# A change to a kernel

A Trainium2 kernel in Tile. Each change is traced through the code before it is run; then its result is given, and at the end why.

## The inputs

From the reference program:

~~~python
D_MODEL = 1024
BATCH = 1
SEQ = 256
DEPTH = 2
CTX_LEN = 256
GRID_W = 64
N_HEADS = 8
QK_NOPE_DIM = 128
QK_ROPE_DIM = 64
V_HEAD_DIM = 128
Q_LORA_RANK = 256
KV_LORA_RANK = 256
ROPE_BASE = 10000.0
Q_BLOCK = 128
MLA_SCALE = (QK_NOPE_DIM + QK_ROPE_DIM) ** -0.5
MLA_WIDTH = N_HEADS * V_HEAD_DIM
S5_WIDTH = 1024
S5_GROUP = 16
S5_GROUPS = S5_WIDTH // S5_GROUP
S5_STATE = 64
DT_MIN = 1e-3
DT_MAX = 1e-1
D_FF = 2816
FFN_RESIDUAL_WEIGHT = 0.5
N_ADA = 9
EPS = 1e-6
IN_SPLITS = (Q_LORA_RANK, KV_LORA_RANK, QK_ROPE_DIM, S5_WIDTH, D_MODEL)
IN_COLS = Q_LORA_RANK + KV_LORA_RANK + QK_ROPE_DIM + S5_WIDTH + 2 * D_MODEL
kernel_name = "hybrid_mla_s5_macaron_dit"
~~~

The reference program's inputs, by name, type and shape:

~~~text
x: float32 [1, 256, 1024]
c: float32 [1, 1024]
ctx: float32 [1, 256, 1024]
c_ctx: float32 [1024]
ada_w: float32 [2, 1024, 9216]
ada_b: float32 [2, 9216]
norm_pre: float32 [2, 3, 1024]
norm_post: float32 [2, 3, 1024]
ffn_w_gate: float32 [2, 2, 1024, 2816]
ffn_w_up: float32 [2, 2, 1024, 2816]
ffn_w_down: float32 [2, 2, 2816, 1024]
w_in: float32 [2, 1024, 3648]
q_norm: float32 [2, 256]
w_uq: float32 [2, 256, 1536]
kv_norm: float32 [2, 256]
w_ukv: float32 [2, 256, 2048]
w_o_mla: float32 [2, 1024, 1024]
s5_a_re: float32 [2, 2, 64, 64]
s5_a_im: float32 [2, 2, 64, 64]
s5_log_dt: float32 [2, 2, 64]
s5_b_re: float32 [2, 2, 64, 64, 16]
s5_b_im: float32 [2, 2, 64, 64, 16]
s5_c_re: float32 [2, 2, 64, 16, 64]
s5_c_im: float32 [2, 2, 64, 16, 64]
s5_d: float32 [2, 1024]
glu_w: float32 [2, 1024, 1024]
glu_b: float32 [2, 1024]
w_o_s5: float32 [2, 1024, 1024]
w_out: float32 [2, 1024, 1024]
~~~

## The kernel

This version passes the check below. Parts that the changes do not touch are left out, as marked.

~~~python
from contextlib import ExitStack
import numpy as np
import concourse.bass as bass
import concourse.tile as tile
from concourse import mybir
F32 = mybir.dt.float32
F32R = mybir.dt.float32r
I32 = mybir.dt.int32
AF = mybir.ActivationFunctionType
ALU = mybir.AluOpType
PSUM = bass.MemoryType.PSUM
DRAM = bass.MemoryType.DRAM
L = 2
# ... lines 14 to 25 stand in the diff
    return bass.AP(tensor=a.tensor, offset=a.offset + extra, ap=[list(a.ap[0])] + [list(d) for d in dims])
def _f(t):
    return t.bitcast(F32)
# ... lines 29 to 35 left out
        lead = segs[i][:1] if i < len(segs) - 1 else segs[i]
# ... lines 37 to 41 left out
class Trunk:
    def __init__(self, tc, ctx, io):
# ... lines 44 to 50 left out
        self.wp = pool("weights")
# ... lines 52 to 58 stand in the diff
        self.n += 1
        return f"{p}{self.n}"
# ... lines 61 to 68 stand in the diff
        return self.pp.tile([128, 512], F32, name=self.name("acc"), tag="acc", bufs=3)
    def aux(self):
# ... lines 71 to 78 stand in the diff
            while f[0] <= self.now:
                try:
                    d = next(f[2])
                except StopIteration:
                    self.fillers.remove(f)
                    break
# ... lines 85 to 140 stand in the diff
        nc.tensor.matmul(out, hi, rl, start=False, stop=False, skip_group_check=shared)
        nc.tensor.matmul(out, lo, rh, start=False, stop=stop, skip_group_check=shared)
# ... lines 143 to 145 left out
    def split(self, src, n=512, hi=None, lo=None, scale=None):
        hi = self.blk(n, F32R, "hi") if hi is None else hi
        lo = self.blk(n, F32R, "lo") if lo is None else lo
        self.nc.scalar.activation(hi, src, AF.Copy)
        self.nc.vector.tensor_tensor(lo, src, _f(hi), op=ALU.subtract)
        return hi, lo
    def part(self, t, h):
        if t.shape[-1] == 256:
            return t.rearrange("p (s k) -> p s k", s=8)
# ... lines 155 to 170 stand in the diff
        nc.vector.tensor_tensor(w, y, y, op=ALU.mult)
        nc.vector.tensor_tensor(w, w, v, op=ALU.mult)
# ... lines 173 to 203 stand in the diff
        tiles = {}
        nxt = 0
        def load(upto):
# ... lines 207 to 213 stand in the diff
                nxt += 1
        tail = []
        def finish(l, m, h, row):
            tp = self.aux()[:, 0:128]
            nc.tensor.transpose(tp, row, self.ident)
            c = m * 8 + h * 4
            nc.vector.tensor_tensor(_ap(self.mods[l], c * 2, [[2, 4], [1, 2]]), _ap(tp, 0, [[32, 4], [1, 2]]),
                                    _ap(self.adab, l * 72 + c, [[1, 4], [0, 2]]), op=ALU.add)
# ... lines 222 to 231 stand in the diff
                                 w[:, j * 128:(j + 1) * 128], start=False, stop=False, skip_group_check=True)
# ... lines 233 to 239 stand in the diff
        yield
# ... lines 241 to 244 left out
        while not all(self.have.get((l, m)) for m in (3 * s, 3 * s + 1)):
            next(self.ada)
        A = self.const([128, 16], name="cA")
# ... lines 248 to 253 left out
    def make_gcoef(self, l, s, weight):
# ... lines 255 to 257 left out
        G = self.const([128, 16], name="cG")
        g = self.npost[:, (l * 3 + s) * 8:(l * 3 + s) * 8 + 8].unsqueeze(2).to_broadcast([128, 8, 2])
        v = self.modv(l, 3 * s + 2).rearrange("p (b r) -> p b r", r=2)
        o = G.rearrange("p (b r) -> p b r", r=2)
# ... lines 262 to 275 stand in the diff
                for j in range(LEAD):
                    if len(ws) == j:
                        ws.append(self.wget())
# ... lines 279 to 285 stand in the diff
        for _ in range(n):
            if next(self.ada, 0) == 0:
                return
# ... lines 289 to 291 left out
        nc.vector.tensor_tensor(sg, sg, pu, op=ALU.mult)
        nc.scalar.activation(out[0], sg, AF.Copy)
        nc.vector.tensor_tensor(out[1], sg, _f(out[0]), op=ALU.subtract)
    def ffn(self, l, f, xonly, nrm, nxt):
# ... lines 296 to 302 left out
        def evac(h, j, bank):
            if j not in g:
# ... lines 305 to 316 stand in the diff
                pg, pu_ = self.acc()[:, 0:n], self.acc()[:, 0:n]
# ... lines 318 to 344 left out
        for h in ((1,) if xonly else (0, 1)):
            u = 0
            for ob in range(NB):
                po = self.acc()[:, 0:256]
                for k in range(len(seg)):
                    if u // 8 == len(ws):
                        ws.append(self.wget())
                    rhs = tuple(self.part(t, h) for t in g[seg[k]])
                    self.mm3(po, ws[u // 8], u % 8, rhs, k == 0, k == len(seg) - 1)
# ... lines 354 to 365 stand in the diff
        xo = last
        n = 256 if xo else 512
# ... lines 368 to 375 left out
        s5 = self.s5_run(l, xo)
# ... lines 377 to 382 left out
        def evac(hf, j, bank):
            for i in range(2):
                b = 2 * j + i
                if hf == 0:
                    ut[b] = self.blk(name="u")
# ... lines 388 to 399 stand in the diff
        for b in range(LEAD, NB):
# ... lines 401 to 407 left out
        def lora(rhs, nn, gcol, r0):
            raw = []
            for b in range(2):
                w = self.wget()
                p = self.acc()
                self.gemm(p[:, 0:nn], w, rhs)
# ... lines 414 to 431 stand in the diff
        fq = lora(hx if xo else hp, n, self.qn, 0)
# ... lines 433 to 457 left out
        self.drain(s5)
# ... lines 459 to 473 left out
        m1 = []
# ... lines 475 to 519 left out
        whole = NB if xo else 4
        for b in range(whole):
# ... lines 522 to 544 stand in the diff
        p = self.aux()[:, 0:256]
# ... lines 546 to 550 left out
    def attention(self, l, xo, cq, ckv, krh, krl):
# ... lines 552 to 573 left out
        def project_kv(g):
# ... lines 575 to 581 left out
            for tp in range(2):
                p = self.acc()
                for i in range(2):
                    t = tp * 2 + i
                    out = p[:, i * 256:(i + 1) * 256]
# ... lines 587 to 593 stand in the diff
                vv.append(self.split(p))
# ... lines 595 to 671 left out
    def cmul(self, ore, oim, are, aim, bre, bim, tmp):
        v = self.nc.vector.tensor_tensor
        v(ore, are, bre, op=ALU.mult)
        v(tmp[0], aim, bim, op=ALU.mult)
        v(ore, ore, tmp[0], op=ALU.subtract)
        v(oim, are, bim, op=ALU.mult)
        v(tmp[1], aim, bre, op=ALU.mult)
        v(oim, oim, tmp[1], op=ALU.add)
    def s5_tables(self, l):
# ... lines 681 to 691 stand in the diff
        v.tensor_tensor(x, are, ldt, op=ALU.mult)
# ... lines 693 to 703 left out
        v.tensor_scalar(tw.bitcast(I32), kf, 127.0, 8388608.0, op0=ALU.add, op1=ALU.mult)
# ... lines 705 to 728 left out
        cs, nr, ni, f1, f2, inv = kf, r, q, u, u2, s
        v.tensor_scalar(cs, omc, -1.0, 1.0, op0=ALU.mult, op1=ALU.add)
        v.tensor_tensor(nr, em, cs, op=ALU.mult)
        v.tensor_tensor(nr, nr, omc, op=ALU.subtract)
        v.tensor_tensor(ni, ex, sn, op=ALU.mult)
        v.tensor_tensor(inv, are, are, op=ALU.mult)
# ... lines 735 to 738 left out
        v.tensor_tensor(f1, nr, are, op=ALU.mult)
# ... lines 740 to 742 left out
        v.tensor_tensor(f2, ni, are, op=ALU.mult)
        v.tensor_tensor(tw, nr, aim, op=ALU.mult)
# ... lines 745 to 750 left out
        A = slice(0, 64)
        r8 = self.s5c["r8"]
# ... lines 753 to 759 stand in the diff
            pc.append(ph[:, 64 * i:64 * i + 64])
            ps.append(ph2[:, 64 * i:64 * i + 64])
            v.tensor_tensor(w, ps[i], ps[i], op=ALU.mult)
            v.tensor_scalar(pc[i + 1], w, -2.0, 1.0, op0=ALU.mult, op1=ALU.add)
# ... lines 764 to 771 stand in the diff
            for m, (a, b) in zip((1, 2, 4), cols):
                bb = [t.unsqueeze(2).to_broadcast([128, 64, m]) for t in (a, b)]
# ... lines 774 to 776 left out
        E = {}
        E["lo"] = ladder([(pc[3 + i], ps[3 + i]) for i in range(3)])
        yield
# ... lines 780 to 786 stand in the diff
# ... lines 787 to 791 left out
            for m in (1, 2, 4):
                k = min(m, 8 - i0 - m)
                bb = [t[:, :, i0 + m - 1:i0 + m].to_broadcast([128, 64, k]) for t in (Rv, Iv)]
                o = slice(i0 + m, i0 + m + k)
# ... lines 796 to 812 stand in the diff
        g1, g2 = self.s5c["g1"], self.s5c["g2"]
        v.tensor_copy(g1, f1[:, B])
# ... lines 815 to 817 left out
    def s5_build(self, l):
# ... lines 819 to 822 left out
        X, F, E = self.s5t["X"], self.s5t["F"], self.s5t["E"]
# ... lines 824 to 828 left out
        def step():
            due = []
            for q in queue:
                q[0] -= 1
                if q[0] <= 0:
                    due.append(q)
            for q in due:
# ... lines 836 to 849 stand in the diff
                                               (es, (hi[0], lo[1], hi[1], lo[0]), ALU.add, w2)):
# ... lines 851 to 858 left out
# ... lines 859 to 865 stand in the diff
# ... lines 866 to 872 left out
            if b + 1 < NB:
                nxt = load(b + 1)
# ... lines 875 to 881 stand in the diff
                    def mm(col, n, ops):
                        for i, (d, gi, rhs) in enumerate(ops):
# ... lines 884 to 890 left out
                for d in range(2):
# ... lines 892 to 904 stand in the diff
                        xs = [_ap(X[0][j], g0 * 8, [[8, 4], [1, 8], [0, 16]]) for j in range(2)]
# ... lines 906 to 918 left out
            for d in range(2):
                sgn = -1 if d == 0 else 1
                c0 = (8 * b + d) * 8 + (7 if d == 0 else 0)
                fr, fi = (_ap(t, c0, [[16, 4], [sgn, 8], [0, 16]]) for t in F)
# ... lines 923 to 929 stand in the diff
                    def tr(o=o, d=d, ri=ri, stg=stg):
# ... lines 931 to 937 stand in the diff
                    step()
                    yield
# ... lines 940 to 942 left out
    def s5_run(self, l, xo):
        nc = self.nc
        v = nc.vector.tensor_tensor
        kk = 32 if xo else 64
        k0 = 32 if xo else 0
        V = lambda t: t.rearrange("p (c j) -> p c j", j=64)
        def rev(t, off, x_only=False):
            if x_only:
# ... lines 951 to 963 stand in the diff
            kd = self.k_dram[l][b]
            for s in range(8):
                src = bass.AP(tensor=kd.tensor, offset=kd.offset + (7 - s) * 16, ap=[[240, 16], [16 * 240, 8], [1, 128]])
# ... lines 967 to 973 stand in the diff
            py = self.aux()
            for gi in range(8):
# ... lines 976 to 980 left out
                for i, (w, c, rhs) in enumerate(ops):
                    for hh in range(2):
                        nc.tensor.matmul(py[64 * hh:64 * hh + 64, gi * kk:(gi + 1) * kk],
# ... lines 984 to 990 stand in the diff
        m_next = load_m(0)
        while self.u_ready < 1:
# ... lines 993 to 996 left out
        for b in range(NB + 1):
# ... lines 998 to 1007 left out
            for a in range(4):
                for d in range(2):
                    for ri in range(2):
                        c0 = a * 256 + d * 128 + ri * 64
                        for g2 in range(2):
# ... lines 1013 to 1015 left out
                            nc.tensor.matmul(ps[64 * g2:64 * g2 + 64, c0:c0 + 64], lhs, rhs, start=True, stop=True)
            pf, tt = load_p(b)
# ... lines 1018 to 1024 stand in the diff
            yield
            v(V(t3), V(ec), si, op=ALU.mult)
# ... lines 1027 to 1029 left out
            nc.scalar.activation(V(R), _ap(self.s5c["r8"], 8 * b, [[1, 8], [0, 64]]), AF.Copy)
            if b + 1 < NB:
# ... lines 1032 to 1038 stand in the diff
            if b + 1 < NB:
# ... lines 1040 to 1046 stand in the diff
            v(t2, w2, es, op=ALU.mult)
            v(t3, w1, es, op=ALU.mult)
# ... lines 1049 to 1061 left out
        items = []
        add = lambda src, n, hold=False: items.append((src, n, hold))
# ... lines 1064 to 1085 left out
    def run(self):
# ... lines 1087 to 1092 left out
        self.misc = self.pp.tile([128, 512], F32, name="misc", tag="misc", bufs=1)
# ... lines 1094 to 1099 stand in the diff
        self.s5c = dict(r8=self.const([128, 64]), g1=self.const([128, 128]), g2=self.const([128, 128]), bz=self.const([128, 512]))
        self.ada = self.ada_gen([(l, m) for l in range(L) for m in range(9)])
        self.adab = self.const([128, 144], name="adab")
        self.ident = self.const([128, 128], name="ident")
# ... lines 1104 to 1117 left out
        bld = self.s5_build(0)
# ... lines 1119 to 1135 stand in the diff
        self.sin = ld([128, 256], io["sin"], "sin")
        self.npost = ld([128, 48], io["npost"], "npost")
        self.qn = ld([128, 4], io["qn"], "qn")
# ... lines 1139 to 1148 stand in the diff
                self.make_coef(l, 1)
                return Norm(self, (l, 0), (l, 1), y, False)
# ... lines 1151 to 1158 left out
            nrm = self.ffn(l, 0, False, nrm, to_mixer)
# ... lines 1160 to 1167 stand in the diff
        return t
class Norm:
# ... lines 1170 to 1222 stand in the diff
def _cols(v):
# ... lines 1224 to 1254 left out
    wi, wq, wkv, sq = [], [], [], []
# ... lines 1256 to 1258 left out
        wi.append(_blocks(np.concatenate([_chan(u, 1), cq, ckv, kr, kr, gm, gs], axis=1)))
# ... lines 1260 to 1262 left out
        wq.append(np.concatenate([nope, rope], axis=2))
# ... lines 1264 to 1266 left out
        wkv.append(np.concatenate([kn, vv], axis=2))
# ... lines 1268 to 1274 left out
    pa = p.reshape(L, 3, 2, 32, 2, 64).transpose(0, 4, 5, 1, 3, 2).reshape(L, 128, 3, 64)
# ... lines 1276 to 1283 left out
    b1, b2 = st(bs)
# ... lines 1285 to 1303 left out
def kernel(**inputs):
# ... lines 1305 to 1308 left out
    for k, v in layout(inputs).items():
# ... lines 1310 to 1316 stand in the diff
    return np.ascontiguousarray(y.transpose(3, 2, 0, 1).reshape(1, 256, 1024))
~~~

## The check

Each version is built for the chip and then run in the instruction-level simulator with its race detector on. The run must end, and the outputs must be finite and agree with the reference within bounds. A version can fail by a data race, a semaphore race, a deadlock, NaN or inf, wrong values, a read of memory that it has not written, or a refusal by the build. The simulator fills memory that was never written with NaN and refuses most reads of bytes that still belong to an earlier tile. Tile gives a tile its slot at its first write; tiles of one tag take their slots in the order in which the code first writes them, while other ready work may be reordered; a deadlock over slots is found when the kernel is built.

## Change 1, to the kernel above

~~~diff
--- before.py
+++ after.py
@@ -14,12 +14,13 @@
 D = 1024
 TOK = 512
 NB = 8
-FF_SEGS = (7, 6, 5, 4)
-LEAD = 6
+FF_SEGS = (5, 5, 4, 4, 4)
+LEAD = 4
+LATE_A, LATE_B = 100, 100
 SCALE = float((128 + 64) ** -0.5)
 EPS = 1e-6
-SLOT = 512
-SLOTS = 69
+TEMPS = ("sq", "bc", "pn", "po", "rs", "sg", "rp", "adr")
+SLOTS, HALVES, S5_SLOTS = 42, 12, 22
 MAGIC = 12582912.0
 def _ap(t, extra, dims):
     a = t if isinstance(t, bass.AP) else t[:]
@@ -52,7 +53,6 @@
         self.bp = pool("blocks")
         self.pp = pool("psum", space=PSUM)
         self.dp = pool("scratch", space=DRAM)
-        ctx.enter_context(tc.manual_schedule())
         self.now = 0.0
         self.fillers = []
     def name(self, p):
@@ -61,8 +61,11 @@
     def const(self, shape, dt=F32, name="c"):
         return self.cp.tile(shape, dt, name=self.name(name))
     def blk(self, n=512, dt=F32, name="b"):
-        t = self.bp.tile([128, SLOT], dt, name=self.name(name), tag="slot", bufs=SLOTS)
-        return t[:, 0:n]
+        if n <= 256 and name in TEMPS:
+            return self.bp.tile([128, 256], dt, name=self.name(name), tag="half", bufs=HALVES)[:, 0:n]
+        return self.bp.tile([128, 512], dt, name=self.name(name), tag="slot", bufs=SLOTS)[:, 0:n]
+    def sblk(self, n=512, dt=F32, name="b"):
+        return self.bp.tile([128, 512], dt, name=self.name(name), tag="s5", bufs=S5_SLOTS)[:, 0:n]
     def sm(self, n, dt=F32, tag="sm"):
         return self.bp.tile([128, n], dt, name=self.name(tag), tag=f"{tag}{n}", bufs=2 if n >= 64 else 6)
     def acc(self):
@@ -71,8 +74,15 @@
         return self.pp.tile([128, 512], F32, name=self.name("aux"), tag="aux", bufs=2)
     def wide(self):
         return self.pp.tile([128, 1024], F32, name=self.name("wide"), tag="wide", bufs=1)
-    def add_filler(self, gen, interval, delay=0.0):
-        self.fillers.append([self.now + delay, interval, gen])
+    def add_filler(self, gen, interval, delay=0.0, late=0):
+        def lowered():
+            while True:
+                with self.tc.high_priority(-late):
+                    d = next(gen, 0)
+                if d == 0:
+                    return
+                yield d
+        self.fillers.append([self.now + delay, interval, lowered() if late else gen, gen])
     def tick(self, ns):
         self.now += ns
         for f in list(self.fillers):
@@ -85,56 +95,53 @@
                 f[0] += f[1] if d is None else d
     def drain(self, gen=None):
         for f in list(self.fillers):
-            if gen is None or f[2] is gen:
+            if gen is None or f[3] is gen:
                 for _ in f[2]:
                     pass
                 self.fillers.remove(f)
-    RAW, SPL = 3, 3
-    LA_S, LA_D = 2, 5
+    RAW, SPL = 5, 4
+    LA_S, LA_D = 4, 8
     def set_stream(self, items):
-        self.items = items
-        self.i_raw = self.i_spl = self.i_get = 0
+        self.chunks = [(src[:, c:min(c + 512, n)], min(512, n - c), hold)
+                       for src, n, hold in items for c in range(0, n, 512)]
+        self.count = [-(-n // 512) for _, n, _ in items]
+        self.i_raw = self.i_spl = self.i_get = self.i_item = 0
         self.raws, self.spls = {}, {}
     def _pump(self, extra=0):
         nc = self.nc
-        tgt_s = min(self.i_get + self.LA_S + 1 + extra, len(self.items))
-        tgt_d = min(self.i_get + self.LA_D + 1 + extra, len(self.items))
+        tgt_s = min(self.i_get + self.LA_S + 2 * extra, len(self.chunks))
+        tgt_d = min(self.i_get + self.LA_D + 2 * extra, len(self.chunks))
         while self.i_spl < tgt_s or self.i_raw < tgt_d:
             if self.i_raw < tgt_d and self.i_raw < self.i_spl + self.RAW:
-                src, n, _ = self.items[self.i_raw]
-                t = self.wp.tile([128, 1024], F32, name=self.name("raw"), tag="raw", bufs=self.RAW)
+                src, n, _ = self.chunks[self.i_raw]
+                t = self.wp.tile([128, 512], F32, name=self.name("raw"), tag="raw", bufs=self.RAW)
                 nc.sync.dma_start(t[:, 0:n], src)
                 self.raws[self.i_raw] = t
                 self.i_raw += 1
             elif self.i_spl < tgt_s:
-                _, n, hold = self.items[self.i_spl]
-                r = self.raws.pop(self.i_spl)
+                _, n, hold = self.chunks[self.i_spl]
+                r = self.raws.pop(self.i_spl)[:, 0:n]
                 if hold:
-                    w = []
-                    for c in range(0, n, 512):
-                        hi, lo = self.blk(512, F32R, "whh"), self.blk(512, F32R, "whl")
-                        nc.scalar.activation(hi, r[:, c:c + 512], AF.Copy)
-                        nc.gpsimd.tensor_tensor(lo, r[:, c:c + 512], _f(hi), op=ALU.subtract)
-                        w.append((hi, lo))
+                    hi, lo = self.blk(n, F32R, "whh"), self.blk(n, F32R, "whl")
                 else:
-                    hi = self.wp.tile([128, 1024], F32R, name=self.name("whi"), tag="whi", bufs=self.SPL)
-                    lo = self.wp.tile([128, 1024], F32R, name=self.name("wlo"), tag="wlo", bufs=self.SPL)
-                    nc.scalar.activation(hi[:, 0:n], r[:, 0:n], AF.Copy)
-                    nc.vector.tensor_tensor(lo[:, 0:n], r[:, 0:n], _f(hi[:, 0:n]), op=ALU.subtract)
-                    w = (hi, lo)
-                self.spls[self.i_spl] = w
+                    hi, lo = (self.wp.tile([128, 512], F32R, name=self.name(t), tag=t, bufs=self.SPL)[:, 0:n]
+                              for t in ("whi", "wlo"))
+                nc.scalar.activation(hi, r, AF.Copy)
+                (nc.gpsimd if hold else nc.vector).tensor_tensor(lo, r, _f(hi), op=ALU.subtract)
+                self.spls[self.i_spl] = hi, lo
                 self.i_spl += 1
             else:
                 break
     def wget(self):
         self._pump()
-        w = self.spls.pop(self.i_get)
-        self.i_get += 1
+        n = self.count[self.i_item]
+        w = [self.spls.pop(self.i_get + i) for i in range(n)]
+        self.i_get += n
+        self.i_item += 1
         return w
     def mm3(self, out, w, u, rhs, start, stop, shared=False):
         nc = self.nc
-        if isinstance(w, list):
-            w, u = w[u // 4], u % 4
+        w, u = w[u // 4], u % 4
         hi, lo = w[0][:, u * 128:u * 128 + 128], w[1][:, u * 128:u * 128 + 128]
         rh, rl = rhs
         nc.tensor.matmul(out, hi, rh, start=start, stop=False, skip_group_check=shared)
@@ -155,16 +162,17 @@
         return t.rearrange("p (s h k) -> p s h k", s=8, h=2)[:, :, h, :]
     def flat(self, t):
         return t.rearrange("p (s k) -> p s k", s=8)
-    def stat(self, r, q):
+    def region(self, r, n=1):
+        return self.misc[:, 128 + 64 * r:128 + 64 * (r + n)]
+    def stat(self, r, w, q):
         for j in range(4):
-            self.nc.tensor.matmul(self.misc[32 * j:32 * j + 32, 256 + 64 * r:320 + 64 * r], self.ones,
-                                  q[:, 64 * j:64 * j + 64], start=False, stop=False, skip_group_check=True)
-    def rstd(self, r, width, nr=1):
+            self.nc.tensor.matmul(self.region(r)[32 * j:32 * j + 32], w, q[:, 64 * j:64 * j + 64],
+                                  start=False, stop=False, skip_group_check=True)
+    def rsqrt(self, v):
         nc = self.nc
-        ps = self.misc[:, 256 + 64 * r:256 + 64 * (r + nr)]
-        v, y, w, z = (self.blk(64 * nr, name="rs") for _ in range(4))
-        nc.vector.tensor_scalar(v, ps, 1.0 / width, EPS, op0=ALU.mult, op1=ALU.add)
-        nc.vector.tensor_scalar(y.bitcast(I32), v.bitcast(I32), -0.5, 1597308921.0, op0=ALU.mult, op1=ALU.add)
+        n = v.shape[-1]
+        y, w, z = (self.blk(n, name="rs") for _ in range(3))
+        nc.vector.tensor_scalar(y.bitcast(I32), v.bitcast(I32), -0.5, 1595932665.0, op0=ALU.mult, op1=ALU.add)
         nc.vector.tensor_tensor(w, y, y, op=ALU.mult)
         nc.vector.scalar_tensor_tensor(w, w, -0.703952253, v, op0=ALU.mult, op1=ALU.mult)
         nc.vector.scalar_tensor_tensor(y, w, 1.68191413, y, op0=ALU.add, op1=ALU.mult)
@@ -173,31 +181,35 @@
         nc.vector.tensor_scalar(z, w, 0.375, -1.25, op0=ALU.mult, op1=ALU.add)
         nc.vector.tensor_tensor(z, z, w, op=ALU.mult)
         nc.vector.scalar_tensor_tensor(y, z, 1.875, y, op0=ALU.add, op1=ALU.mult)
-        nc.vector.memset(ps, 0.0)
         return y
-    def spread(self, y, c=0):
-        nc = self.nc
-        p = self.aux()[:, 0:256]
+    def rstd(self, r, width, n=1):
+        v = self.blk(64 * n, name="rs")
+        self.nc.vector.tensor_scalar(v, self.region(r, n), 1.0 / width, EPS, op0=ALU.mult, op1=ALU.add)
+        return self.rsqrt(v)
+    def spread(self, p, y):
         for j in range(4):
-            nc.tensor.matmul(p[:, 64 * j:64 * j + 64], self.ident[:, 32 * j:32 * j + 1].to_broadcast([128, 128]),
-                             y[:, c:c + 64], start=True, stop=True)
-        bc = self.blk(256, name="bc")
-        nc.scalar.activation(bc, p, AF.Copy)
-        return bc
-    def square(self, r, src):
+            self.nc.tensor.matmul(p[:, 64 * j:64 * j + 64], self.ident[:, 32 * j:32 * j + 1].to_broadcast([128, 128]),
+                                  y, start=True, stop=True)
+    def squares(self, src):
         q = self.blk(256, name="sq")
         self.nc.scalar.activation(self.flat(q) if len(src.shape) == 3 else q, src, AF.Square)
-        self.stat(r, q)
-    def close(self, l, s, i, h, y, po):
-        nc = self.nc
+        return q
+    def start_norm(self, h):
+        for i in range(NB):
+            self.stat(3 * h, self.ones, self.squares(self.part(self.x[i][:], h)))
+        self.nc.vector.tensor_scalar(self.ve[h], self.region(3 * h), D * EPS, None, op0=ALU.add)
+        self.nc.vector.memset(self.region(3 * h), 0.0)
+    def close(self, l, s, i, h, po, fast):
+        G, G2 = self.gcoef[l, s]
         c = i * 2 + h
-        if po is None:
-            po = self.part(y, h)
-        else:
-            po = po if len(po.shape) == 3 else self.flat(po)
-        self.square(h, po)
-        nc.scalar.activation(self.part(y, h), po, AF.Copy, scale=self.gcoef[l, s][:, c:c + 1])
-    ADA_AHEAD = 6
+        q = self.squares(po)
+        xy = self.blk(256, name="sq")
+        e = self.nc.vector if fast else self.nc.gpsimd
+        e.tensor_tensor(self.flat(xy), self.part(self.x[i][:], h), po, op=ALU.mult)
+        self.stat(3 * h, self.ones, q)
+        self.stat(3 * h + 1, G2[:, c:c + 1].to_broadcast([128, 32]), q)
+        self.stat(3 * h + 2, G[:, c:c + 1].to_broadcast([128, 32]), xy)
+    ADA_AHEAD = 4
     def ada_gen(self, units):
         nc = self.nc
         pieces = [(l, m, h, kt) for l, m in units for h in range(2) for kt in range(8)]
@@ -207,7 +219,8 @@
             nonlocal nxt
             while nxt < min(upto, len(pieces)):
                 l, m, h, kt = pieces[nxt]
-                w = self.blk(512, name="aw")
+                w = (self.blk(512, name="aw") if nxt < 32 else
+                     self.bp.tile([128, 512], F32, name=self.name("aw"), tag="aw", bufs=self.ADA_AHEAD))
                 c = m * 1024 + h * 512
                 nc.sync.dma_start(w, self.io["ada_w"][l, kt * 128:(kt + 1) * 128, c:c + 512])
                 tiles[nxt] = w
@@ -222,10 +235,10 @@
             if h == 1:
                 self.have[l, m] = True
         for i, (l, m, h, kt) in enumerate(pieces):
-            load(i + self.ADA_AHEAD)
+            load(i + (self.ADA_AHEAD if i + self.ADA_AHEAD > 32 else 24))
             if kt == 2 and tail:
                 finish(*tail.pop())
-            c = (i // 8 % 2) * 128
+            c = 0
             w = tiles.pop(i)
             for j in range(4):
                 nc.tensor.matmul(self.misc[32 * j:32 * j + 32, c:c + 128], self.silu[:, kt, :],
@@ -233,7 +246,7 @@
             if kt == 7:
                 row = self.sm(128, tag="adr")
                 nc.scalar.activation(row, self.misc[:, c:c + 128], AF.Copy)
-                nc.vector.memset(self.misc[:, c:c + 128], 0.0)
+                nc.scalar.activation(self.misc[:, c:c + 128], self.zeros, AF.Copy)
                 tail.append((l, m, h, row))
             yield
         finish(*tail.pop())
@@ -262,14 +275,16 @@
         nc.vector.tensor_tensor(o, v, g, op=ALU.mult)
         if weight != 1.0:
             nc.vector.tensor_scalar(G, G, weight, None, op0=ALU.mult)
-        self.gcoef[l, s] = G
-    def lead(self, nrm, evac, each):
+        G2 = self.const([128, 16], name="cG2")
+        nc.vector.tensor_tensor(G2, G, G, op=ALU.mult)
+        self.gcoef[l, s] = G, G2
+    def lead(self, nrm, evac):
         ws = []
         halves = (1,) if nrm.xonly else (0, 1)
         for h in halves:
             banks = None
             for k in range(NB):
-                nrm.need(h, k + 1)
+                nrm.block(h, k)
                 if banks is None:
                     banks = [self.acc() for _ in range(LEAD // 2)]
                 rhs = tuple(self.part(t, h) for t in nrm.h[k])
@@ -279,7 +294,6 @@
                     c = j % 2 * 256
                     self.mm3(banks[j // 2][:, c:c + 256], ws[j], k, rhs, k == 0 and c == 0, k == NB - 1, True)
                 self.now += LEAD * 345
-                each(h, k)
             for j in range(LEAD // 2):
                 evac(h, j, banks[j])
     def fill_ada(self, n):
@@ -305,12 +319,7 @@
                 g[j] = self.blk(n, F32R, "hi"), self.blk(n, F32R, "lo")
             sg = self.flat(self.blk(256, name="sg"))
             self.gated(sg, self.flat(bank[:, 0:256]), self.flat(bank[:, 256:512]), [self.part(t, h) for t in g[j]])
-        def each(h, k):
-            if not xonly and h == 0:
-                nrm.step(1, 2 if k else 1)
-                if k == NB - 1:
-                    self.fill_ada(8)
-        self.lead(nrm, evac, each)
+        self.lead(nrm, evac)
         hh = nrm.h
         for kind, si, b in plan[LEAD // 2:]:
             if kind == "gu":
@@ -354,12 +363,11 @@
                     u += 1
                 yv = self.part(y[ob], h)
                 nc.vector.tensor_tensor(yv, yv, self.flat(po), op=ALU.add)
-                self.close(l, s, ob, h, y[ob], None)
+                self.close(l, s, ob, h, yv, ob > 5)
                 self.now += len(seg) * 345
                 if h == 1:
                     self._pump(ob // 2 + 1)
-                    if not xonly:
-                        out.step(0, 1 if ob == 0 else 2)
+            out.chain(h)
         return out
     def mixer(self, l, last, nrm, nxt):
         nc = self.nc
@@ -388,12 +396,7 @@
                 nc.scalar.activation(self.part(ut[b], hf), self.flat(bank[:, i * 256:i * 256 + 256]), AF.Copy)
                 if hf == 1:
                     store_u(b)
-        def each(hf, k):
-            if hf == 0:
-                nrm.step(1, 2 if k else 1)
-                if k == NB - 1:
-                    self.fill_ada(8)
-        self.lead(nrm, evac, each)
+        self.lead(nrm, evac)
         h = nrm.h
         hp = [(perm(a), perm(b)) for a, b in h]
         hx = [(xcols(a), xcols(b)) for a, b in h]
@@ -414,18 +417,19 @@
                 r = self.blk(nn, name="lr")
                 nc.scalar.activation(r, p[:, 0:nn], AF.Copy)
                 for c in range(0, nn, 256):
-                    self.square(r0 + c // 256, r[:, c:c + 256])
+                    self.stat(r0 + c // 256, self.ones, self.squares(r[:, c:c + 256]))
                 raw.append(r)
                 self.tick(8 * 1.35 * nn)
             def fin():
                 rs = self.rstd(r0, 256, nn // 256)
-                bcs = [self.spread(rs, c // 4) for c in range(0, nn, 256)]
+                nc.vector.memset(self.region(r0, nn // 256), 0.0)
+                bc = self.aux()[:, 0:nn]
+                for c in range(0, nn, 256):
+                    self.spread(bc[:, c:c + 256], rs[:, c // 4:c // 4 + 64])
                 out = []
                 for b in range(2):
-                    for i, bc in enumerate(bcs):
-                        v = raw[b][:, i * 256:i * 256 + 256]
-                        nc.vector.scalar_tensor_tensor(v, v, gcol[:, l * 2 + b:l * 2 + b + 1], bc,
-                                                       op0=ALU.mult, op1=ALU.mult)
+                    nc.vector.scalar_tensor_tensor(raw[b], raw[b], gcol[:, l * 2 + b:l * 2 + b + 1], bc,
+                                                   op0=ALU.mult, op1=ALU.mult)
                     out.append(self.split(raw[b], nn))
                 return out
             return fin
@@ -522,23 +526,29 @@
             w = self.wget()
             p = self.acc()
             self.gemm(p[:, 0:n], w, mm)
+            nc.scalar.activation(y[b], p[:, 0:n], AF.Copy)
             for hf in ((1,) if xo else (0, 1)):
-                self.close(l, 1, b, hf, y[b], self.part(p[:, 0:n], hf))
+                self.close(l, 1, b, hf, self.part(y[b], hf), xo and b > 5)
             if xo and b >= 4:
                 self._pump(b - 3)
             self.tick(8 * Un)
+        if xo:
+            out.chain(1)
+            return out
         ws = []
-        for hf in () if xo else (0, 1):
+        for hf in (0, 1):
             for b in range(whole, NB):
                 if hf == 0:
                     ws.append(self.wget())
                 p = self.acc()[:, 0:256]
                 self.gemm(p, ws[b - whole], [tuple(self.part(t, hf) for t in m) for m in mm])
-                self.close(l, 1, b, hf, y[b], p)
+                yv = self.part(y[b], hf)
+                nc.scalar.activation(yv, self.flat(p), AF.Copy)
+                self.close(l, 1, b, hf, yv, b > 5)
                 self.now += 8 * 345
                 if hf == 1:
                     self._pump(b - whole + 1)
-                    out.step(0, 3)
+            out.chain(hf)
         return out
     def rope(self, t):
         nc = self.nc
@@ -587,7 +597,7 @@
                     for kt in range(2):
                         ch, cl = ckv[kt]
                         c = slice(t * 128, (t + 1) * 128)
-                        wh, wl = (w_[:, (4 + 2 * kt) * 128:(6 + 2 * kt) * 128] for w_ in wk)
+                        wh, wl = (w_[:, 2 * kt * 128:(2 * kt + 2) * 128] for w_ in wk[1])
                         nc.tensor.matmul(out, ch[:, c], wh, start=(kt == 0), stop=False)
                         nc.tensor.matmul(out, ch[:, c], wl, start=False, stop=False)
                         nc.tensor.matmul(out, cl[:, c], wh, start=False, stop=(kt == 1))
@@ -681,11 +691,11 @@
         nc = self.nc
         v = nc.vector
         W = 192
-        prm, prm2 = self.blk(2 * W, name="prm"), self.blk(W, name="prm")
+        prm, prm2 = self.sblk(2 * W, name="prm"), self.sblk(W, name="prm")
         nc.sync.dma_start(prm, self.io["s5p"][l, :, 0:2 * W])
         nc.sync.dma_start(prm2, self.io["s5p"][l, :, 2 * W:3 * W])
         are, aim, ldt = prm[:, 0:W], prm[:, W:2 * W], prm2
-        tt = [self.blk(512, name="ta") for _ in range(8)]
+        tt = [self.sblk(512, name="ta") for _ in range(8)]
         T = [t[:, i * W:(i + 1) * W] for t in tt for i in range(2)][:15]
         x, th, kf, r, q, tw, em, ex, u, u2, s, c, sh, omc, sn = T
         nc.scalar.activation(ldt, ldt, AF.Exp)
@@ -753,7 +763,7 @@
         v.tensor_tensor(r8, ex[:, A], ex[:, A], op=ALU.mult)
         v.tensor_tensor(r8, r8, r8, op=ALU.mult)
         v.tensor_tensor(r8, r8, r8, op=ALU.mult)
-        ph, ph2 = self.blk(512, name="ph"), self.blk(512, name="ph2")
+        ph, ph2 = self.sblk(512, name="ph"), self.sblk(512, name="ph2")
         pc, ps = [cs[:, A]], [sn[:, A]]
         for i in range(8):
             w = self.sm(64, tag="phw")
@@ -764,8 +774,8 @@
             v.scalar_tensor_tensor(ps[i + 1], ps[i], 2.0, pc[i], op0=ALU.mult, op1=ALU.mult)
         yield
         def ladder(cols):
-            tc_, ts_ = self.blk(512, name="lc"), self.blk(512, name="ls")
-            w1, w2 = self.blk(512, name="w1"), self.blk(512, name="w2")
+            tc_, ts_ = self.sblk(512, name="lc"), self.sblk(512, name="ls")
+            w1, w2 = self.sblk(512, name="w1"), self.sblk(512, name="w2")
             C, S, W1, W2 = (t.rearrange("p (c j) -> p c j", j=8) for t in (tc_, ts_, w1, w2))
             v.memset(C[:, :, 0:1], 1.0)
             v.memset(S[:, :, 0:1], 0.0)
@@ -780,7 +790,7 @@
         E["hi"] = ladder([(pc[6 + i], ps[6 + i]) for i in range(3)])
         yield
         X = {}
-        tmp = [self.blk(512, name="xt") for _ in range(2)]
+        tmp = [self.sblk(512, name="xt") for _ in range(2)]
         V = lambda t: t.rearrange("p (c j) -> p c j", j=8)
         def powers(re, im, cr, ci, i0):
             Rv, Iv, W1, W2 = (V(t) for t in (re, im, tmp[0], tmp[1]))
@@ -796,17 +806,17 @@
                 self.cmul(Rv[:, :, o], Iv[:, :, o], Rv[:, :, i0:i0 + k], Iv[:, :, i0:i0 + k],
                           bb[0], bb[1], (W1[:, :, 0:k], W2[:, :, 0:k]))
         for d in range(2):
-            re, im = self.blk(512, name="xr"), self.blk(512, name="xi")
+            re, im = self.sblk(512, name="xr"), self.sblk(512, name="xi")
             c = slice(64 + 64 * d, 128 + 64 * d)
             powers(re, im, abr[:, c], abi[:, c], 0)
             v.tensor_scalar(re, re, self.sgn, None, op0=ALU.mult)
             v.tensor_scalar(im, im, -1.0, None, op0=ALU.mult)
             X[d] = (re, im)
             yield
-        re, im = self.blk(512, name="fr"), self.blk(512, name="fi")
+        re, im = self.sblk(512, name="fr"), self.sblk(512, name="fi")
         powers(re, im, abr[:, A], abi[:, A], 1)
         yield
-        fo = (self.blk(512, name="fo"), self.blk(512, name="fo"))
+        fo = (self.sblk(512, name="fo"), self.sblk(512, name="fo"))
         fb = [t[:, A].unsqueeze(2).to_broadcast([128, 64, 8]) for t in (f1, f2)]
         self.cmul(V(fo[0]), V(fo[1]), V(re), V(im), fb[0], fb[1], (V(tmp[0]), V(tmp[1])))
         B = slice(64, 192)
@@ -836,14 +846,14 @@
                 queue.remove(q)
                 q[1]()
         def load(b):
-            t = [self.blk(k, name="pa") for k in (512, 512, 256)]
+            t = [self.sblk(k, name="pa") for k in (512, 512, 256)]
             for i, k in enumerate((512, 512, 256)):
                 nc.sync.dma_start(t[i], self.io["s5b"][l, b, :, i * 512:i * 512 + k])
             return t
         VE = lambda t: t.rearrange("p (c a b) -> p c a b", a=8, b=8)
         nxt = load(0)
         for b in range(NB):
-            ec, es, w1, w2 = (self.blk(512, name="e") for _ in range(4))
+            ec, es, w1, w2 = (self.sblk(512, name="e") for _ in range(4))
             hi = [_ap(t, 64 * b, [[8, 8], [1, 8], [0, 8]]) for t in E["hi"]]
             lo = [_ap(t, 64 * b, [[8, 8], [0, 8], [1, 8]]) for t in E["lo"]]
             for o, (x1, y1, x2, y2), op, w in ((ec, (hi[0], lo[0], hi[1], lo[1]), ALU.subtract, w1),
@@ -859,7 +869,7 @@
         for b in range(NB):
             stg = self.stg[l][b]
             pa, pb, pc = nxt
-            w, w2 = self.blk(256, name="bw"), self.blk(256, name="bw")
+            w, w2 = self.sblk(256, name="bw"), self.sblk(256, name="bw")
             dst = [_ap(bz, d * 256, [[64, 4], [48, 2], [1, 16]]) for d in range(2)]
             for d in range(2):
                 gs = [t[:, d * 64 + 8 * b:d * 64 + 8 * b + 8].unsqueeze(2).to_broadcast([128, 8, 16]) for t in (g1, g2)]
@@ -875,7 +885,7 @@
             step()
             yield
             kp = self.wide()
-            c0 = self.blk(256, name="c0")
+            c0 = self.sblk(256, name="c0")
             nc.vector.tensor_scalar(c0, pa[:, 256:512], self.sgn, None, op0=ALU.mult)
             def kernels(PT, half, stg=stg, kp=kp, c0=c0):
                 for j in (2 * half, 2 * half + 1):
@@ -892,13 +902,13 @@
                     o = 2048 + d * 1024 + half * 512
                     nc.gpsimd.dma_start(stg[:, o:o + 512], PT[d])
             def kout(b=b, kp=kp):
-                kb = self.blk(240, name="kb")
+                kb = self.sblk(240, name="kb")
                 nc.scalar.activation(kb, kp[:, 0:240], AF.Copy)
                 later(1, lambda: nc.gpsimd.dma_start(self.k_dram[l][b], kb))
             for half in range(2):
                 PT = {}
                 for d in range(2):
-                    P, W = self.blk(512, name="P"), self.blk(512, name="PW")
+                    P, W = self.sblk(512, name="P"), self.sblk(512, name="PW")
                     g0 = 8 * b + 4 * half
                     cs = [_ap(t, d * 128 + 64 * half, [[16, 4], [0, 8], [1, 16]]) for t in (pa[:, 256:512], pc)]
                     if d == 0:
@@ -923,7 +933,7 @@
                 br = _ap(pa, d * 64, [[16, 4], [0, 8], [1, 16]])
                 bi = _ap(pa, 128 + d * 64, [[16, 4], [0, 8], [1, 16]])
                 for ri, (x1, y1, x2, y2, op) in enumerate(((fr, br, fi, bi, ALU.subtract), (fr, bi, fi, br, ALU.add))):
-                    o, w = self.blk(512, name="mt"), self.blk(512, name="mw")
+                    o, w = self.sblk(512, name="mt"), self.sblk(512, name="mw")
                     v(V(o), x1, y1, op=ALU.mult)
                     v(V(w), x2, y2, op=ALU.mult)
                     v(o, o, w, op=op)
@@ -931,7 +941,7 @@
                         p = self.aux()
                         for a in range(4):
                             nc.tensor.transpose(p[:, a * 128:(a + 1) * 128], o[:, a * 128:(a + 1) * 128], self.ident)
-                        m = self.blk(512, name="m1")
+                        m = self.sblk(512, name="m1")
                         nc.scalar.activation(m, p, AF.Copy)
                         later(1, lambda: nc.gpsimd.dma_start(stg[:, (d * 2 + ri) * 512:(d * 2 + ri + 1) * 512], m))
                     later(3, tr)
@@ -951,13 +961,13 @@
                 return _ap(t, off + 63, [[-1, 32]])
             return _ap(t, off + 31, [[32, 2], [-1, 32]])
         def load_m(b):
-            t = [self.blk(512, name="m1l") for _ in range(6)]
+            t = [self.sblk(512, name="m1l") for _ in range(6)]
             for i in range(6):
                 c = i * 512 if i < 4 else 2048 + i * 512
                 nc.sync.dma_start(t[i], self.stg[l][b][:, c:c + 512])
             return t
         def load_p(b):
-            t = [self.blk(512, name="pl") for _ in range(4)]
+            t = [self.sblk(512, name="pl") for _ in range(4)]
             for i in range(4):
                 nc.sync.dma_start(t[i], self.stg[l][b][:, 2048 + i * 512:2560 + i * 512])
             tt = self.bp.tile([128, 1024], F32, name=self.name("tt"), tag="tt", bufs=1)
@@ -967,7 +977,7 @@
                 nc.sync.dma_start(tt[16 * s:16 * s + 16].rearrange("p (g c) -> p g c", g=8), src)
             return t, tt
         def load_u(b):
-            uc = self.blk(512, name="uc")
+            uc = self.sblk(512, name="uc")
             nc.gpsimd.dma_start(uc, self.u_dram[l][b].rearrange("s (c g) k -> (s c) (g k)", c=16))
             return uc
         def readout(b, X, uc, pf, tt):
@@ -984,7 +994,7 @@
                                          w[:, c + 64 * hh:c + 64 * hh + 64], rhs, start=(i == 0), stop=(i == 2))
             return py
         def store(b, py):
-            yo = self.blk(8 * kk, name="yo")
+            yo = self.sblk(8 * kk, name="yo")
             nc.scalar.activation(yo, py[:, 0:8 * kk], AF.Copy)
             dst = self.y_dram[l][b].rearrange("s (c g) k -> (s c) g k", c=16)[:, :, 0:kk]
             nc.gpsimd.dma_start(dst, yo.rearrange("p (g k) -> p g k", g=8))
@@ -1018,7 +1028,7 @@
             yield
             pv = ps.rearrange("p (c r j) -> p c r j", r=2, j=64)
             sr, si = pv[:, :, 0, :], pv[:, :, 1, :]
-            t1, t2, t3, t4 = (self.blk(512, name="t") for _ in range(4))
+            t1, t2, t3, t4 = (self.sblk(512, name="t") for _ in range(4))
             v(V(t1), V(ec), sr, op=ALU.mult)
             v(V(t2), V(es), si, op=ALU.mult)
             v(t1, t1, t2, op=ALU.add)
@@ -1032,7 +1042,7 @@
                 m_next = load_m(b + 1)
             yield
             nc.vector.memset(V(R)[:, :, 0:1], 0.0)
-            w1, w2 = (self.blk(512, name="w") for _ in range(2))
+            w1, w2 = (self.sblk(512, name="w") for _ in range(2))
             nc.vector.tensor_tensor_scan(w1, R, t1, 0.0, op0=ALU.mult, op1=ALU.add)
             nc.vector.tensor_tensor_scan(w2, R, t3, 0.0, op0=ALU.mult, op1=ALU.add)
             yield
@@ -1040,7 +1050,7 @@
                 while self.u_ready <= b + 1:
                     yield
                 u_next = load_u(b + 1)
-            X = [self.blk(512, name="X") for _ in range(2)]
+            X = [self.sblk(512, name="X") for _ in range(2)]
             for t in X:
                 nc.gpsimd.memset(V(t)[:, :, 0:1], 0.0)
             v(t1, w1, ec, op=ALU.mult)
@@ -1094,6 +1104,9 @@
         nc.vector.memset(self.misc, 0.0)
         self.ones = self.const([128, 32])
         nc.vector.memset(self.ones, 1.0)
+        self.zeros = self.const([128, 128])
+        nc.vector.memset(self.zeros, 0.0)
+        self.ve = [self.const([128, 64], name="ve") for _ in range(2)]
         self.mods = [self.const([128, 144]) for _ in range(L)]
         self.have, self.coef, self.gcoef = {}, {}, {}
         self.s5t = None
@@ -1119,17 +1132,13 @@
         for i in range(NB):
             self.fill_ada(3)
             nc.sync.dma_start(self.x[i], io["x"][i])
-            next(bld)
-            if i:
-                for h in range(2):
-                    self.square(2 + h, self.part(self.x[i - 1][:], h))
+            with self.tc.high_priority(-4000):
+                next(bld)
+        nrm = Norm(self, None, (0, 0), None, False)
         for h in range(2):
-            self.square(2 + h, self.part(self.x[NB - 1][:], h))
+            self.start_norm(h)
+            nrm.chain(h)
         self._pump(4)
-        nrm = Norm(self, None, (0, 0), None, False)
-        nrm.step(0)
-        self.fill_ada(4)
-        nrm.step(1)
         self.make_coef(0, 0)
         self.rot = ld([128, 128], io["rot"], "rot")
         self.cos = ld([128, 256], io["cos"], "cos")
@@ -1139,10 +1148,11 @@
         self.kvn = ld([128, 4], io["kvn"], "kvn")
         self.sd = ld([128, 16], io["sd"], "sd")
         self.gb = ld([128, 16], io["gb"], "gb")
-        self.add_filler(self.ada, 2600.0, 2000.0)
+        self.add_filler(self.ada, 2600.0, 2000.0, LATE_A)
         for l in range(L):
             xo = l == L - 1
-            self.add_filler(bld, 3300.0, 1000.0)
+            if l == 0:
+                self.add_filler(bld, 3300.0, 1000.0, LATE_B)
             def to_mixer(y):
                 self.drain(bld)
                 self.s5t = None
@@ -1160,8 +1170,10 @@
             nrm = self.mixer(l, xo, nrm, to_ffn2)
             if not xo:
                 bld = self.s5_build(l + 1)
+                self.add_filler(bld, 6000.0, 1000.0, LATE_B)
             nrm = self.ffn(l, 1, xo, nrm, to_next)
-        nrm.finish()
+        for i in range(NB):
+            nrm.block(1, i)
     def _ld(self, shape, src, name):
         t = self.const(shape, name=name)
         self.nc.sync.dma_start(t, src)
@@ -1170,53 +1182,49 @@
     def __init__(self, T, post, pre, y, xonly, out=None):
         self.T, self.post, self.pre, self.y, self.xonly, self.out = T, post, pre, y, xonly, out
         self.h = [None] * NB
-        self.done = {0: 0, 1: 0}
-        self.gens = {h: self.gen(h) for h in ((1,) if xonly else (0, 1))}
-    def gen(self, h):
+        self.bc = {}
+    def chain(self, h):
+        T, v = self.T, self.T.nc.vector
+        bc = T.aux()
+        self.bc[h] = T.flat(bc[:, 0:256]), T.flat(bc[:, 256:512])
+        if self.post is not None:
+            r = T.rstd(3 * h, D)
+            T.spread(bc[:, 0:256], r)
+            if self.pre is not None:
+                a = T.blk(64, name="rs")
+                v.tensor_tensor(a, r, T.region(3 * h + 1), op=ALU.mult)
+                v.scalar_tensor_tensor(a, T.region(3 * h + 2), 2.0, a, op0=ALU.mult, op1=ALU.add)
+                v.tensor_tensor(a, a, r, op=ALU.mult)
+                v.tensor_tensor(T.ve[h], T.ve[h], a, op=ALU.add)
+            v.memset(T.region(3 * h, 3), 0.0)
+        if self.pre is not None:
+            w = T.blk(64, name="rs")
+            v.tensor_scalar(w, T.ve[h], D * EPS, 1.0 / D, op0=ALU.max, op1=ALU.mult)
+            T.spread(bc[:, 256:512], T.rsqrt(w))
+    def block(self, h, i):
         T, nc = self.T, self.T.nc
+        b1, b2 = self.bc[h]
+        xv = T.part(T.x[i][:], h)
+        c = i * 2 + h
         if self.post is not None:
-            bc = T.flat(T.spread(T.rstd(h, D)))
-            yield
-            for i in range(NB):
-                t = T.blk(256, name="po")
-                xv = T.part(T.x[i][:], h)
-                nc.vector.tensor_tensor(T.flat(t), T.part(self.y[i], h), bc, op=ALU.mult)
-                add = nc.vector if i == NB - 1 else nc.gpsimd
-                add.tensor_tensor(xv, xv, T.flat(t), op=ALU.add)
-                if self.out is not None:
-                    nc.sync.dma_start(self.out[i].rearrange("p (s k) -> p s k", s=8), xv)
-                else:
-                    T.square(2 + h, xv)
-                yield
+            G = T.gcoef[self.post][0]
+            t = T.flat(T.blk(256, name="po"))
+            nc.vector.scalar_tensor_tensor(t, T.part(self.y[i], h), G[:, c:c + 1], b1, op0=ALU.mult, op1=ALU.mult)
+            (nc.vector if i < 2 else nc.gpsimd).tensor_tensor(xv, xv, t, op=ALU.add)
+        if self.out is not None:
+            nc.sync.dma_start(self.out[i].rearrange("p (s k) -> p s k", s=8), xv)
         if self.pre is None:
             return
-        bc = T.flat(T.spread(T.rstd(2 + h, D)))
-        yield
         A, B = T.coef[self.pre]
-        n = 256 if self.xonly else 512
-        for i in range(NB):
-            c = i * 2 + h
-            if self.h[i] is None:
-                self.h[i] = T.blk(n, F32R, "hhi"), T.blk(n, F32R, "hlo")
-            hi, lo = (T.part(t, h) for t in self.h[i])
-            t, w = (T.flat(T.blk(256, name="pn")) for _ in range(2))
-            nc.vector.tensor_tensor(t, T.part(T.x[i][:], h), bc, op=ALU.mult)
-            nc.scalar.activation(hi, t, AF.Identity, bias=B[:, c:c + 1], scale=A[:, c:c + 1])
-            nc.scalar.activation(w, t, AF.Identity, bias=B[:, c:c + 1], scale=A[:, c:c + 1])
-            nc.vector.tensor_tensor(lo, w, _f(hi), op=ALU.subtract)
-            self.done[h] = i + 1
-            yield
-    def step(self, h, n=1):
-        for _ in range(n):
-            if next(self.gens[h], 0) == 0:
-                return
-    def need(self, h, k):
-        while self.done[h] < k:
-            next(self.gens[h])
-    def finish(self):
-        for g in self.gens.values():
-            for _ in g:
-                pass
+        if self.h[i] is None:
+            n = 256 if self.xonly else 512
+            self.h[i] = T.blk(n, F32R, "hhi"), T.blk(n, F32R, "hlo")
+        hi, lo = (T.part(t, h) for t in self.h[i])
+        t, w = (T.flat(T.blk(256, name="pn")) for _ in range(2))
+        nc.vector.tensor_tensor(t, xv, b2, op=ALU.mult)
+        nc.scalar.activation(hi, t, AF.Identity, bias=B[:, c:c + 1], scale=A[:, c:c + 1])
+        nc.scalar.activation(w, t, AF.Identity, bias=B[:, c:c + 1], scale=A[:, c:c + 1])
+        nc.vector.tensor_tensor(lo, w, _f(hi), op=ALU.subtract)
 def build(tc, io):
     with ExitStack() as ctx:
         Trunk(tc, ctx, io).run()
@@ -1310,7 +1318,7 @@
         arrays[f"in_{k}_dram"] = v
         io[k] = nc.dram_tensor(f"in_{k}_dram", v.shape, mybir.dt.from_np(v.dtype), kind="ExternalInput").ap()
     io["out"] = nc.dram_tensor("out_0_dram", (8, 128, 256), F32, kind="ExternalOutput").ap()
-    with tile.TileContext(nc) as tc:
+    with tile.TileContext(nc, schedule_with_timeline_sim=True) as tc:
         build(tc, io)
     r = run_bass_kernel_spmd(nc, [arrays], core_ids=[0])
     y = np.asarray(r.results[0]["out_0_dram"]).reshape(8, 128, 8, 32)
~~~

### Trace

1. Hunks in order.
- Constants: `FF_SEGS` sums to 22 as before, `LEAD` 4, pools `slot` 42, `half` 12, `s5` 22.
- `manual_schedule` is removed; the context gains `schedule_with_timeline_sim`.
- `blk`/`sblk` split tiles over three tags; fillers added with `late` run at lowered priority, and `drain` matches `f[3]`.
- The weight stream uses 512-column chunks: `raw` 5, `whi`/`wlo` 4, lookahead 4 and 8. `wget` returns a list; `mm3` and `project_kv` index it.
- `misc` gets 64-column regions from column 128. `rsqrt` is split out and its seed constant goes from 1597308921 to 1595932665.
- `start_norm`, `Norm.chain` and `Norm.block` are new, and `close` is rewritten; `spread` results stay in an `aux` PSUM tile.
- Ada uses tag `aw`, columns 0:128 only, cleared by a ScalarE copy of `zeros`.
- The S5 tiles move to `sblk`; `s5_build(l + 1)` becomes a filler during ffn 1.

2. Seed constant: is the new start value inside the range the iteration handles? The seed bits are C − bits(v)/2. For v = 1, bits/2 = 0x1FC00000.
- Old: 1597308921 = 0x5F34FFF9, seed 0x3F74FFF9 ≈ 0.957. Then 0.957² × 0.70395 = 0.6448 and y = 0.957 × (1.6819 − 0.6448) = 0.9926.
- New: 1595932665 = 0x5F1FFFF9, seed 0x3F5FFFF9 ≈ 0.875. Then 0.7656 × 0.70395 = 0.5390 and y = 0.875 × 1.1429 = 1.0001.
- For v = 2: seed 0x3F1FFFF9 ≈ 0.625, y = 0.625 × (1.6819 − 0.5500) = 0.7075 against 0.7071.
The new constant fits the two coefficients better, and the third-order step follows. No fault.

3. Norm algebra. The new x is x + r·G·y, so its sum of squares is Σx² + r(2ΣGxy + rΣG²y²). `close` puts Σy² in region 3h, ΣG²y² in 3h+1 and ΣGxy in 3h+2. `chain` forms `a = r*region(3h+1)`, adds twice region 3h+2, multiplies by r and adds to `ve[h]`. That matches. `start_norm` writes `ve[h]` with Σx² + D·EPS before the first `chain` reads it, and `max(…, D*EPS)/D` gives mean plus EPS. G is no longer applied in `close`; `block` applies it once. Each VectorE op takes one PSUM tensor input. The GpSimd product in `close` reads `x` and `po`; every printed caller passes a view of `y` in SBUF, never a bank.

4. `misc` bits and regions. Regions 0 to 5 are columns 128 to 511, disjoint from ada's 0:128. Every matmul into `misc` has `start=False`, and `memset(self.misc, 0.0)` precedes them. The Trainium skill, PSUM page, states that a zero seed without `first_mm` is right whether the bit is set or clear. Clears: `start_norm` clears region 3h, `chain` clears 3h to 3h+2, `fin` clears its own. For h = 1 those are regions 3 to 5, so `close` for h = 1 never touches what `chain(0)` reads. With `c = 0`, unit n+1 accumulates after the `zeros` copy, a tracked write of the same bytes; `zeros` is written in `run` beforehand.

5. Weight stream. At `wget` with `i_get` = g, `_pump` splits up to chunk g+3. Chunks g and g+1 are handed out and g+2, g+3 wait: 4 tiles, equal to `SPL`. Chunk g+3 takes the slot of g−1, whose matmuls precede it unless a caller keeps it. `lead` keeps `ws` over both halves: 4 items, 8 chunks. That needs `hold`, which is set in lines left out. `_pump(extra)` goes past 4; those chunks are held or wait at most for the matmuls of earlier chunks. Raw loads stay below `i_spl + RAW`. In `project_kv`, old columns (4+2kt)·128 lie in 512 to 1023, which is chunk 1 at 2kt·128, so `wk[1]` is right.

6. `aux` has `bufs=2`. `chain(0)` and `chain(1)` each take one tile, and both stay live until the next `lead` has run its blocks. Does a third `aux` write stand in between and feed those blocks? At the start: `chain(0)` writes tile A, `chain(1)` tile B, then `make_coef(0, 0)` runs `next(self.ada)` until units (0,0) and (0,1) are done. Each `finish` writes `self.aux()`. `block` reads `bc` and also `coef`, which needs `mods` from `finish`. A `finish` traced after B would wait for A, A for `block(0, 7)`, that block for `coef`: a cycle.

7. Count of ada steps. Unit (0,1), h = 1, is pieces 24 to 31; its `finish` runs at the next `kt == 2`, piece 34, so 35 steps are needed. The printed loop gives 8 × 3 = 24. In the old code the `spread` tiles were copied out at once, so late `finish` calls cost nothing there. The removed `fill_ada(4)` brought the old total of printed steps to 28 before `make_coef`, which supplied the rest. In the new code `finish` at piece 26 and piece 34 falls after both chains unless lines 1104 to 1117 advance the generator by at least 11 steps; those lines are left out. The new first `load(24)` and the `nxt < 32` threshold show the first 32 pieces are loaded early but do not show the step count.

8. With the printed steps alone: `finish` at piece 26 is the third live `aux` tile. Order of first writes is fixed per tag, so it waits for A. A's columns 256:512 are read by `tensor_tensor(t, xv, b2)` in every `block(0, i)`. That read itself does not need `coef`; only the activations on `t` do. This corrects step 6: the cycle runs through slots. Each block allocates `t` and `w` under tag `half`, first written in the order t0, w0, t1, w1. `w0` is written by an activation needing `A` and `B`, so t1 cannot be first written before `coef` exists. A is released only after t7. The cycle closes: `finish` waits for A, A for t7, t7 for w0, w0 for `coef`, `coef` for `finish`.

9. Later boundaries. `to_mixer` calls `make_coef(l, 1)` before the closes and chains, so those `finish` calls precede them. `lead` advances `self.now` without `tick`, so no filler is traced between chains and blocks. Where `make_gcoef` is called lies in lines left out.

10. Slots. `slot` drops from 69 to 42. At the last ffn segment: 16 `h` tiles (released after the last gate), 8 `y`, 8 `g`, and held chunks, among them the lead chunks at 16 tiles. In `lead`: 16 + 8 + 16 + `g` 4 = 44 if `y` and held tiles all come from `blk`, though `y` tiles free as blocks of half 1 run, after `evac(0)` has written `g`. The allocation of `y` is left out, so this is possible, not shown. Space falls: 42·2 + 12 + 44 + 26 + 8 = 174 KiB against 138 + 36 = 174 KiB, so it is in fact equal.

11. Weighing. Values, operand legality and first writes close. The remaining risk is slot order: the `aux` cycle of step 8 follows from the printed counts, and only unprinted ada steps would avoid it; the `slot` count of step 10 is a second candidate. Both would be found at build time, so a deadlock is the forecast.

Verdict before the run: it deadlocks (chance of passing: 36 in 100).

### Result

The version deadlocked.

~~~text
DeadlockException: Deadlock detected!
Tile aux166_719 (needed by I-720, InstMatmult from kernel.py::231) is waiting for a slot of tag 'aux' of pool 'psum' (bufs=2); all of that tag's slots are held by aux106_543, aux119_612.
Tile whi270_1314 (needed by I-1316, InstActivation from kernel.py::129) is waiting for a slot of tag 'whi' of pool 'weights' (bufs=4); all of that tag's slots are held by whi153_689, whi156_695, whi159_701, whi162_707.
Tile raw272_1318 (needed by I-1319, InstDMACopy from kernel.py::118) is waiting for a slot of tag 'raw' of pool 'weights' (bufs=5); all of that tag's slots are held by raw152_687, raw155_693, raw158_699, raw161_705, raw269_1312.
Tile adr242_1165 (needed by I-1166, InstActivation from kernel.py::248) is waiting for a slot of tag 'adr128' of pool 'blocks' (bufs=2); all of that tag's slots are held by adr169_750, adr92_459.
Tile aw85_416 (needed by I-417, InstDMACopy from kernel.py::225) is waiting for a slot of tag 'aw' of pool 'blocks' (bufs=4); all of that tag's slots are held by aw70_351, aw71_357, aw83_404, aw84_410.
If the tiles on a line above must be live at the same time, raise bufs= for their tag or give some of them another tag.
  line 1321, in kernel: with tile.TileContext(nc, schedule_with_timeline_sim=True) as tc:
~~~

## Trying a fix

Step 8 found this cycle. The message's `aux106_543` and `aux119_612` are the tiles of `chain(0)` and `chain(1)`; `aux166_719` belongs to the transpose in `finish`, line 231. `make_coef(0, 0)` must therefore finish its ada steps before either chain takes `aux`.

~~~diff
--- before.py
+++ after.py
@@ -1135,4 +1135,5 @@
             with self.tc.high_priority(-4000):
                 next(bld)
+        self.make_coef(0, 0)
         nrm = Norm(self, None, (0, 0), None, False)
         for h in range(2):
@@ -1140,5 +1141,4 @@
             nrm.chain(h)
         self._pump(4)
-        self.make_coef(0, 0)
         self.rot = ld([128, 128], io["rot"], "rot")
         self.cos = ld([128, 256], io["cos"], "cos")
~~~

Both `finish` calls that feed the first coefficients now write and release `aux` before the chains, so `block` waits for nothing behind its own tile. No tile is added. The other waiting tags in the message likely follow from this stall. The risk left is a later fault that this one hid, above all among the 42 `slot` tiles or the 22 `s5` tiles, whose full counts rest on unprinted lines. A pass is somewhat more likely than not. Chance of passing: 60 in 100.

The patched version passed the check.

The pass confirms that ordering the ada steps before the chains clears the build's deadlock; the patched version was not run on a chip. "must therefore finish its ada steps before either chain" is too strong: one free `aux` slot serves each `finish`. "Both `finish` calls" is false: four feed these coefficients, two stood behind the chains. The cure gives up placing that ada work after the first norm in the code. The whole change stays.

## Why change 1 failed

By the check's rules, tiles of one tag are first written in code order; and a slot frees only after the last access to its tile, here a read. A reader that needs, directly or through slots of another tag, what a later tile of the same tag produces can therefore never run when every slot of the tag is held by tiles that wait in this way. Before the change, `spread` copied each result to SBUF at once with a ScalarE copy that needed no `coef`, so each `aux` tile that it took was released whatever the ada steps still owed.

On a chip. The build stops while the instructions are being ordered, so no program exists and nothing reaches a chip.

The trace in hindsight. Steps 6 to 8 decided it, and they hold with the route of step 6 as step 8 corrects it: two live `aux` tiles, a `finish` at piece 26 as the third, and the way through tag `half` and `coef`.

Step 7 left open whether unprinted lines supply the 11 missing ada steps; the message shows that they do not. Step 5 (`hold`), step 9 (`make_gcoef`) and step 10 (allocation of `y`) also rested on left-out lines. The second candidate, 44 tiles against `slot` 42, stops nothing: the patched version keeps 42 and passes. In step 10, "Space falls" is false by its own sum, and "in fact equal" holds only for the pools counted: the new constants `zeros`, `ve` and `cG2` add about 1.4 KiB per partition. Step 1 is too broad where it gives ada the tag `aw`: the first 32 pieces take `slot` tiles. That pass also settles the weight-stream and value doubts for the check.

To carry over. When a change drops the copy out of a PSUM tile and leaves late readers on it, count the tag's live tiles against `bufs` up to the last reader. Then check whether any allocation of that tag traced in between, including one inside a generator, produces something those readers wait for, directly or through slots of another tag.
